# Hybrid layer: gated mixer branches, cross-attention over memory, and feed-forward

A Trainium2 kernel in Tile, and a series of changes to it. Each change is traced through the code, then its result is given.

The kernel runs a 512-token, 1024-wide layer as a list of jobs: most jobs name a weight block, which is loaded and split into a high and a low F32R part, and a body that multiplies it on the PE into one or more of eight PSUM banks (tags `mm`, `av`, `sc` and `tr`, two each). Attention heads, convolutions and norms are generators in `Background`; `tick` steps the first two in the queue as PE time passes, and `drain` steps all tasks of one name to their end. The code order of instructions is therefore the order in which bodies and generator steps are interleaved while the kernel is built. Tiles share slots by tag, for example three for `e`, two each for `qk`, `ck` and `fbias`, and one for `v`. Data dependences and slot releases order the engines; a few `tc.issue_after` edges add ordering only.

## The inputs

The reference program's inputs, by name, type and shape:

~~~text
x: float32 [1, 512, 1024]
mem: float32 [1, 256, 1024]
norm_mix_pre: float32 [1, 1024]
norm_mix_post: float32 [1, 1024]
w_in: float32 [1, 1024, 5640]
b_fgt: float32 [1, 8]
lam_q1: float32 [1, 64]
lam_k1: float32 [1, 64]
lam_q2: float32 [1, 64]
lam_k2: float32 [1, 64]
diff_norm: float32 [1, 128]
b_glu: float32 [1, 1024]
conv_dw: float32 [1, 31, 512]
conv_dw_b: float32 [1, 512]
conv_ln_g: float32 [1, 512]
conv_ln_b: float32 [1, 512]
sc_w: float32 [1, 3, 512]
w_branch: float32 [1, 4, 512, 1024]
w_gate: float32 [1, 1024, 4096]
b_gate: float32 [1, 4096]
w_out: float32 [1, 1024, 1024]
norm_x_pre: float32 [1, 1024]
norm_x_post: float32 [1, 1024]
norm_mem: float32 [1, 1024]
w_xq: float32 [1, 1024, 512]
w_xkv: float32 [1, 1024, 1024]
w_xo: float32 [1, 512, 1024]
norm_ffn_pre: float32 [1, 1024]
norm_ffn_post: float32 [1, 1024]
w_up: float32 [1, 1024, 5632]
ffn_dw: float32 [1, 3, 5632]
ffn_dw_b: float32 [1, 5632]
w_down: float32 [1, 2816, 1024]
~~~

## The kernel

This version passes the check below. Parts that the changes do not touch are left out, as marked.

~~~python
import math
from collections import deque
from contextlib import ExitStack
from types import SimpleNamespace
import concourse.bass as bass
import concourse.tile as tile
from concourse import mybir
from concourse._compat import with_exitstack
F32 = mybir.dt.float32
F32R = mybir.dt.float32r
AF = mybir.ActivationFunctionType
ALU = mybir.AluOpType
AX = mybir.AxisListType
PSUM = bass.MemoryType.PSUM
DRAM = bass.MemoryType.DRAM
P = 128
S = 512
D = 1024
NT = S // P
NK = D // P
BR = 512
HD = 64
MEM = 256
DFF = 2816
NF = DFF // P
EPS = 1e-6
WB = 2 * 520
LINE = 256
HALF_SHIFT = 16
BIG = -float(2.0 ** 100)
LAMBDA_INIT = 0.8 - 0.6 * math.exp(-0.3 * 0)
O_AQ, O_AK, O_AV, O_FQ, O_FK, O_FV, O_FG = 0, 512, 1024, 1536, 2048, 2560, 3072
O_CA, O_CG, O_SX, O_SB, O_SC = 3080, 3592, 4104, 4616, 5128
class Background:
# ... lines 35 to 37 left out
    def add(self, gen, name):
        self.queue.append([name, gen, 0.0])
    def step(self, task):
        try:
            cost, wait = next(task[1])
        except StopIteration:
            self.queue.remove(task)
            return 0.0
        task[2] = self.clock + wait
        return cost
    def tick(self):
        self.credit = min(self.credit + (self.clock - self.last) * self.rate, 4.0)
        self.last = self.clock
        for task in list(self.queue[:self.width]):
            while self.credit > 0 and task in self.queue and task[2] <= self.clock:
                self.credit -= self.step(task)
    def drain(self, name):
        while any(t[0] == name for t in self.queue):
            for task in [t for t in self.queue if t[0] == name][:self.width]:
                self.step(task)
@with_exitstack
def hybrid_layer(ctx: ExitStack, tc: tile.TileContext, a: dict, out: bass.AP):
    nc = tc.nc
    V, A, G, PE, SP = nc.vector, nc.scalar, nc.gpsimd, nc.tensor, nc.sync
    gp = ctx.enter_context(tc.tile_pool(name="g", bufs=1))
    psum = ctx.enter_context(tc.tile_pool(name="ps", bufs=4, space=PSUM))
    dram = ctx.enter_context(tc.tile_pool(name="dr", bufs=1, space=DRAM))
    turn_of = SimpleNamespace(n=0, shared=True)
    def bank(tag=None):
        if tag is None:
            turn_of.n += 1
            tag = "av" if turn_of.shared and turn_of.n % 2 else "mm"
        return psum.tile([P, 512], F32, tag=tag, name=f"ps_{tag}", bufs=2)
    def share(shared):
        return None, None, lambda: vars(turn_of).update(n=1, shared=shared)
    x_d, mem_d = a["x"][0], a["mem"][0]
# ... lines 74 to 76 left out
    ident = gp.tile([P, P], F32, name="ident")
# ... lines 78 to 80 left out
    nhalf = gp.tile([P, 8], F32, name="nhalf")
# ... lines 82 to 84 left out
    small = {n: gp.tile([P, k], F32, name=n) for n, k in (("lam", 1), ("bfg", 8), ("s_dn", 1))}
    ht_tiles = [gp.tile([P, NK, S], F32R, tag=n, name=n) for n in ("hth", "htl")]
    w_tiles, w_used = {}, {"wh": 0, "wl": 0}
    def space(pool, name, n):
        if n:
            pool.tile([P, n // 4], F32, name=name)
    for i in range(8):
        n = ("wh", "wl")[i % 2]
        w_tiles[n, i // 2] = gp.tile([P, WB], F32R, tag=f"{n}{i // 2}", name=n)
        if i == 0:
            small.update((n, gp.tile([P, k], F32, name=n)) for n, k in (("s_b_gate", 32), ("s_b_glu", 8), ("s_ln_g", 4)))
        elif i < 6:
            n = ("fz_raw", "fz", "fe", "fu", "fd")[i - 1]
            small[n] = gp.tile([P, NT * 8], F32, name=n)
            space(gp, f"gap{i}", -4 * WB % LINE - 128)
        elif i == 6:
            space(gp, f"gap{i}", -4 * WB % LINE)
    small.update((n, gp.tile([P, k], F32, name=n)) for n, k in (("cq", NT * 8), ("s_ln_b", 4)))
    space(gp, "gap7", 160)
    def weights_tile(kind):
        i = w_used[kind]
        w_used[kind] += 1
        return w_tiles.pop((kind, i), None) or gp.tile([P, WB], F32R, tag=f"{kind}{i % 4}", name=kind)
    def split(ps, hi, lo, scale=None):
        if scale is None:
            A.copy(hi, ps)
            V.tensor_tensor(lo, ps, hi.bitcast(F32), ALU.subtract)
        else:
            A.activation(hi, ps, AF.Copy if isinstance(scale, float) else AF.Identity, scale=scale)
            V.scalar_tensor_tensor(lo, ps, scale, hi.bitcast(F32), ALU.mult, ALU.subtract)
    def same(ins):
        return ins
    def load_raw(src, shape, order=same, more=False):
# ... lines 118 to 124 left out
        else:
            raw = gp.tile([P, WB], F32, tag="wr", name="wr", bufs=2)
        t = raw[:, :n]
        order(SP.dma_start(t.rearrange("p (k c) -> p k c", k=shape[1]) if len(shape) == 3 else t, src))
        return raw, shape
    def split_weights(raw, shape, low=V, order=same, shift=0):
        n = int(math.prod(shape[1:]))
        hi, lo = weights_tile("wh"), weights_tile("wl")
# ... lines 133 to 139 left out
        return view(hi), view(lo)
    def load_weights(src, shape, low=V, order=same, shift=0, more=False):
        return split_weights(*load_raw(src, shape, more=more), low, order, shift)
    def cols(w, c0, n=P, k0=0, nk=NK):
        return w[k0 * P:(k0 + nk) * P, c0:c0 + n].rearrange("(k p) c -> p k c", p=P), [P, nk, n]
    bg = Background(0.7, 2)
# ... lines 146 to 167 left out
    def matmul(ps, lhs, rhs, start, stop):
        PE.matmul(ps, lhs, rhs, start=start, stop=stop)
        bg.clock += max(int(math.prod(rhs.shape[1:])), 256) * 0.00042
    def transpose(ps, x, n=P):
        PE.transpose(ps, x, ident[:n, :n])
        bg.clock += 0.107
# ... lines 174 to 177 left out
    def channel_major(ps, w, act, sl=slice(0, S)):
        hi, lo = w
        nk = hi.shape[1]
        for k in range(nk):
            mm3(ps[:, sl], hi[:, k, :], lo[:, k, :], act[0][:, k, sl], act[1][:, k, sl], k == 0, k == nk - 1)
            if k == 3 < nk - 1:
                bg.tick()
# ... lines 185 to 192 left out
    def rstd_of(pool, parts, n=1):
        m = pool.tile([P, n], F32, tag="st_m", name="st_m", bufs=4)
        r = pool.tile([P, n], F32, tag="st_r", name="st_r", bufs=4)
        G.tensor_tensor(m, parts[0], eps[:, :n], ALU.add)
        for part in parts[1:]:
            G.tensor_tensor(m, m, part, ALU.add)
        G.tensor_tensor(r, m, nhalf[:, :n], ALU.pow)
        return r
    def normed(pool, x_t, gain, y_t, ends=None):
        ms = pool.tile([P, 1], F32, tag="st_s", name="st_s", bufs=4)
# ... lines 203 to 209 left out
        return y_t
    def to_channels(y_t, act, t):
        sl = slice(t * P, (t + 1) * P)
        for half in range(2):
# ... lines 214 to 218 left out
    def new_ht():
        if ht_tiles:
            return ht_tiles.pop(0), ht_tiles.pop(0)
        return (gp.tile([P, NK, S], F32R, tag="hth", name="hth"),
                gp.tile([P, NK, S], F32R, tag="htl", name="htl"))
    ht = new_ht()
    tc.swap_default_side()
    m1 = tc.tile_pool(name="m1", bufs=1)
    m1p = m1.__enter__()
    tc.swap_default_side()
    m2 = tc.tile_pool(name="m2", bufs=1)
    m2p = m2.__enter__()
    m2b = tc.tile_pool(name="m2b", bufs=1)
    m2bp = m2b.__enter__()
    def e4(dtype=F32):
        return m1p.tile([P, 2, S], dtype, tag="e", name="e", bufs=3)
# ... lines 235 to 239 left out
    gain_src = m2bp.tile([1, D], F32, tag="y8b", name="gain_src", bufs=2)
    keep(A.dma_start(gain_src, a["norm_mix_pre"]))
    gain_row = m1p.tile([P, D], F32, tag="pth", name="gain_row", bufs=2)
    keep(G.memset(gain_row[:, 512:], 0.0))
    ones = m1p.tile([P, P], F32, tag="fbias", name="ones", bufs=2)
# ... lines 245 to 250 left out
    xs = m1p.tile([P, NT, D], F32, tag="v", name="xs")
# ... lines 252 to 255 left out
    mask_a = gp.tile([P, S], F32, name="mask_a")
# ... lines 257 to 277 left out
    for i, plan in enumerate(plans):
        r_t = m1p.tile([P, P], F32, tag="fbias" if i == 2 else "ck", name=f"rows{i}", bufs=2)
# ... lines 280 to 294 left out
    for t in range(2):
        y_t = m1p.tile([P, D], F32, tag="ptl", name="nt", bufs=2)
        parts = [m1p.tile([P, 1], F32, tag=f"st_s{i}", name=f"st_s{i}", bufs=2) for i in range(2)]
# ... lines 298 to 306 left out
    wa = [m1p.tile([P, 6 * S], F32R, tag="qk", name="wa", bufs=2)[:, HALF_SHIFT:HALF_SHIFT + 4 * S].rearrange(
# ... lines 308 to 315 left out
    def gained(t, half):
        sl = slice(half * 512, half * 512 + 512)
        keep(V.scalar_tensor_tensor(y01[t][:, sl], xs[:, t, sl], r01[t], gain[half], ALU.mult, ALU.mult))
    def turn(t, half):
        ps = turned[t, half] = bank("av" if half else "tr")
        for k in range(4):
            keep(PE.transpose(ps[:, k * P:(k + 1) * P], y01[t][:, (half * 4 + k) * P:(half * 4 + k + 1) * P], ident))
    def place(t, half, i):
        return ht[i][:, half * 4:half * 4 + 4, t * P:(t + 1) * P]
    def high(t, half):
        keep(A.copy(place(t, half, 0), turned[t, half].rearrange("p (k c) -> p k c", k=4)))
    def low(t, half):
        keep(V.tensor_tensor(place(t, half, 1), turned[t, half].rearrange("p (k c) -> p k c", k=4),
                             place(t, half, 0).bitcast(F32), ALU.subtract))
# ... lines 330 to 368 left out
    for i in range(2):
        for p in range(3):
            first_half(i, p, w_g[i], glu[2:])
            if p == 2 - 2 * i:
                with tc.issue_after(casts[-1].ins):
                    y_t = normed(m1p, xs[:, 2 + i], gain, m1p.tile([P, D], F32, tag="ptl", name="nt", bufs=2))
                to_channels(y_t, ht, 2 + i)
    def pc(name, j=0, n=1):
        i, base = where[name]
        return par[i][:, base + j:base + j + n]
    def to_columns():
        for i, (r_t, n) in enumerate(rows):
            ps = bank("tr")
            transpose(ps[:, :n], r_t[:n, :], n)
            t = gp.tile([P, P], F32, name=f"par{i}")
# ... lines 384 to 398 left out
    class Sums:
        def __init__(self, w, pairs, tile, queue, name):
            self.w, self.tile, self.queue, self.held = w, tile, queue, {}
            self.pairs, self.dram = pairs, dram.tile([pairs * P, 2 * D], F32, name=name)
        def load(self, q):
            if q < self.pairs:
                self.held[q] = [self.tile() for _ in range(2)]
                for i, x in enumerate(self.held[q]):
                    self.queue.dma_start(x, self.w[(2 * q + i) * P:(2 * q + i + 1) * P, :])
        def add(self, q):
            (b11, b12), (b21, b22) = ((x[:, :S], x[:, S:]) for x in self.held[q])
            V.tensor_tensor(b22, b22, b12, ALU.subtract)
            V.tensor_tensor(b12, b12, b11, ALU.subtract)
            V.tensor_tensor(b11, b22, b11, ALU.add)
            V.tensor_tensor(b21, b21, b11, ALU.subtract)
        def store(self, q):
            for i, x in enumerate(self.held.pop(q)):
                self.queue.dma_start(self.dram[q * P:(q + 1) * P, i * D:(i + 1) * D], x)
# ... lines 417 to 431 left out
    SEVEN = {(0, 0): (("M1", 0), ("M6", 1)), (0, 1): (("M5", 2), ("M7", 3)),
# ... lines 433 to 437 left out
    def y8(dtype=F32R):
        return m2p.tile([P, 4, S], dtype, tag="y8", name="y8", bufs=2)
    def y8b():
        return m2bp.tile([P, 4, S], F32R, tag="y8b", name="y8b", bufs=2)
    acc = [m2p.tile([P, S], F32, tag=f"acc{m}", name=f"acc{m}") for m in range(NK)]
    y = {}
    def taps(dst, src, w, n):
        for k in range(n - 1):
            s = n - 1 - k
# ... lines 447 to 449 left out
    def c_jobs():
        st = {}
        def done(j, part, ps):
            if part == 0:
                st[j] = e4()
                A.activation(st[j][:, 0], ps, AF.Identity, bias=half["glu"][:, j:j + 1], scale=0.5)
                return
            e = st.pop(j)
            A.activation(e[:, 1], ps, AF.Tanh, bias=half["glu"][:, 4 + j:5 + j], scale=0.5)
            V.scalar_tensor_tensor(conv_u[:, j], e[:, 1], 1.0, e[:, 0], ALU.add, ALU.mult)
            bg.add(conv_task(j), "conv")
# ... lines 461 to 476 left out
                def body(hi, lo, j=j, part=part):
                    ps = bank()
                    channel_major(ps, (hi, lo), ht)
                    done(j, part, ps)
                yield *cols(w_in, (O_CG if part else O_CA) + j * P), body, V, keep if j == 2 else same
    def lam_task():
        keep(G.dma_start(bfg, a["b_fgt"][0].partition_broadcast(P)))
        e = e4()
        vec = e[:, 0, :6 * HD].rearrange("p (i c) -> p i c", i=6)
        for i in range(2):
            G.dma_start(vec[:, i, :], a[f"lam_q{i + 1}"][0].partition_broadcast(P))
            G.dma_start(vec[:, 2 + i, :], a[f"lam_k{i + 1}"][0].partition_broadcast(P))
        V.tensor_tensor(vec[:, 4:6], vec[:, 0:2], vec[:, 2:4], ALU.mult)
        prods = e[:, 1, 0:2]
        V.tensor_reduce(prods, vec[:, 4:6], AX.X, ALU.add)
        A.activation(prods, prods, AF.Exp)
        V.tensor_tensor(lam, prods[:, 0:1], prods[:, 1:2], ALU.subtract)
        V.tensor_scalar(lam, lam, LAMBDA_INIT, None, ALU.add)
        yield 0.5, 0.0
    conv_ends = []
    def conv_task(j):
# ... lines 498 to 502 left out
        for k in range(n - 1):
# ... lines 504 to 506 left out
            if k == n - 2:
                conv_ends.append(ins.ins)
            yield 0.66, 0.0
    def squares(dst, src, n):
        V.transpose(dst.rearrange("p (b n c) -> p n b c", b=4, c=32), src.rearrange("p (n b c) -> p n b c", b=4, c=32))
    def turn(dst, src, n, between, name, blocks_first=False):
        t = dram.tile([P, n * P], F32, name=name)
        if blocks_first:
            V.transpose(between, src)
        else:
            squares(between, src, n)
        yield 0.1 + 0.14 * n, 0.5
        G.dma_start(t, between)
        yield 0.0, 4.0
        form = t.rearrange("(i r) (b x) -> b r i x", r=32, b=4)
        for b in range(4):
            G.dma_start(dst[b * 32:b * 32 + 32].rearrange("r (i x) -> r i x", i=4), form[b])
        yield 0.0, 5.0
    def conv_norm_task():
        xn = m1p.tile([P, 5, S], F32, tag="qk", name="xn", bufs=2)
        tok, chan = (dram.tile([P, NT * S], F32, name=n) for n in ("conv_tok", "conv_chan"))
        yield 0.0, 2.0
        while len(conv_ends) < 4:
            yield 0.0, 0.5
        sq = conv_u.rearrange("p j c -> p (j c)").rearrange("p (b t j c) -> p j t b c", b=4, t=NT, j=4)
        for j in range(4):
            V.transpose(sq[:, j], conv_y[:, j].rearrange("p (t b c) -> p t b c", t=NT, b=4))
            yield 0.65, 0.0
        G.dma_start(tok, conv_u.rearrange("p j c -> p (j c)"))
        yield 0.0, 4.0
        form = tok.rearrange("(a r) (b x) -> b r a x", r=32, b=4)
        for b in range(4):
            G.dma_start(xn[b * 32:b * 32 + 32, :4], form[b])
        yield 0.0, 5.0
        tokens = xn[:, :4].rearrange("p a (t x) -> p t a x", t=NT)
        sq = conv_y.rearrange("p j c -> p (j c)").rearrange("p (a j t c) -> p t a j c", a=4, j=4, t=NT)
        for t in range(NT):
            st = m1p.tile([P, 6], F32, tag="bn6", name="bn6", bufs=2)
            mv = m1p.tile([P, 2], F32, tag="bn2", name="bn2", bufs=2)
            V.bn_stats(st, tokens[:, t])
            V.bn_aggr(mv, st)
            r = rstd_of(m1p, [mv[:, 1:2]])
            V.tensor_scalar(tokens[:, t], tokens[:, t], mv[:, 0:1], r, ALU.subtract, ALU.mult)
            yield 1.5, 0.0
        for t in range(NT):
            V.transpose(sq[:, t], tokens[:, t].rearrange("p a (j c) -> p a j c", j=4))
            yield 0.65, 0.0
        G.dma_start(chan, conv_y.rearrange("p j c -> p (j c)"))
        yield 0.0, 4.0
        form = chan.rearrange("(b r) (a x) -> a r b x", r=32, a=4)
        for a_ in range(4):
            G.dma_start(xn[a_ * 32:a_ * 32 + 32, :4], form[a_])
        yield 0.0, 5.0
        turned_y = xn[:, :4].rearrange("p b (j t c) -> p j t b c", j=4, t=NT)
        while "d" in y:
            yield 0.0, 2.0
        yield 0.0, 2.0
        y["c"] = (y8(), y8())
        for j in range(4):
            e = e4()
            one, two = (e[:, i].rearrange("p (t b c) -> p t b c", t=NT, b=4) for i in range(2))
            A.activation(one, turned_y[:, j], AF.Identity, bias=pc("ln_b", j), scale=pc("ln_g", j))
            A.activation(two, turned_y[:, j], AF.Tanh, bias=half["ln_b"][:, j:j + 1], scale=half["ln_g"][:, j:j + 1])
            V.scalar_tensor_tensor(e[:, 0], e[:, 1], 1.0, e[:, 0], ALU.add, ALU.mult)
            split(e[:, 0], y["c"][0][:, j], y["c"][1][:, j], 0.5)
            yield 1.4, 1.0
    def d_jobs():
# ... lines 574 to 597 left out
    def v_jobs(c0, dst):
        st = {}
        for kb in range(4):
            def body(hi, lo, kb=kb):
                if kb == 0:
                    st["ps"] = [bank() for _ in range(NT)]
                if kb == 3:
                    v = m1p.tile([P, 2, NT, BR], F32R, tag="v", name="v")
                    dst.append((v[:, 0], v[:, 1]))
                for t in range(NT):
                    sl = slice(t * P, (t + 1) * P)
                    for k in range(2):
                        kk = kb * 2 + k
                        mm3(st["ps"][t], ht[0][:, kk, sl], ht[1][:, kk, sl], hi[:, k], lo[:, k],
                            kk == 0, kk == NK - 1)
                    if kb == 3:
                        split(st["ps"][t], dst[0][0][:, t], dst[0][1][:, t])
            yield *cols(w_in, c0, BR, kb * 2, 2), body
    query_ends = {}
    def qk_jobs(cq, ck, j, then):
        st = {}
        rows = (slice(0, HD), slice(HD, P))
        def body_q(hi, lo):
            qk = st["qk"] = m1p.tile([P, 6, S], F32R, tag="qk", name="qk", bufs=2)
            for c, r in enumerate(rows):
                G.memset(qk[rows[1 - c], 4 + c].bitcast(F32), 0.0)
            ps = bank()
            channel_major(ps, (hi, lo), ht)
            for c, r in enumerate(rows):
                A.copy(qk[r, c], ps[r])
                low = V.tensor_tensor(qk[rows[1 - c], c], ps[r], qk[r, c].bitcast(F32), ALU.subtract)
            query_ends[cq, j] = low.ins
        def body_k(hi, lo):
            qk = st["qk"]
            ps = bank()
            channel_major(ps, (hi, lo), ht)
            for c, r in enumerate(rows):
                A.copy(qk[r, 2 + c], ps[r])
                A.copy(qk[rows[1 - c], 2 + c], ps[r])
                V.tensor_tensor(qk[r, 4 + c], ps[r], qk[r, 2 + c].bitcast(F32), ALU.subtract)
            then(qk)
        yield *cols(w_in, cq + j * P), body_q
        yield *cols(w_in, ck + j * P), body_k
    def scores(ps, qk, c, q0, w):
        q = slice(q0, q0 + P)
        matmul(ps[:, :w], qk[:, c, q], qk[:, 2 + c, :w], True, False)
        matmul(ps[:, :w], qk[:, c, q], qk[:, 4 + c, :w], False, True)
    def to_keys_major(e, n, pt_h, pt_l, local):
# ... lines 646 to 649 left out
        split(ps[:, :n * P].rearrange("p (k c) -> p k c", k=n), pt_h[:, :n, sl], pt_l[:, :n, sl])
    def values(ps, terms, pt, half):
        n = 2 * half + 2
        for kt in range(n):
# ... lines 654 to 658 left out
    def pt_tiles():
        return (m1p.tile([P, 4, 256], F32R, tag="pth", name="pth", bufs=2),
                m1p.tile([P, 4, 256], F32R, tag="ptl", name="ptl", bufs=2))
    def head_tile(tag):
        return m1p.tile([P, S], F32, tag=tag, name=f"head_{tag}", bufs=2)
    def a_task(h, qk, v):
        es, pt, av = {}, None, None
        for step in range(6):
            if step in (3, 5):
                if av is None:
                    av = bank("av")
                vh, vl = (x[:, :, h * P:(h + 1) * P] for x in v[0])
                values(av, lambda kt: ((vh[:, kt], 0), (vh[:, kt], 1), (vl[:, kt], 0)), pt, step // 2 - 1)
            cost = 0.0
            if 1 <= step <= 4:
                if step in (1, 3):
                    pt = pt_tiles()
                to_keys_major(es.pop(step - 1)[:, 0], step, pt[0], pt[1], (step - 1) % 2)
                cost += 0.1 + 0.15 * step
            if step < 4:
                qt, w = step, (step + 1) * P
                e = es[qt] = e4()
                st = m1p.tile([P, 8], F32, tag="st8", name="st8", bufs=4)
                for c in range(2):
                    ps = bank("sc")
                    scores(ps, qk, c, qt * P, w)
                    V.tensor_tensor_reduce(e[:, c, :w], ps[:, :w], mask_a[:, S - w:], scale=1.0,
                                           scalar=-3.0e38, op0=ALU.add, op1=ALU.max,
                                           accum_out=st[:, c:c + 1])
                V.tensor_scalar(st[:, 2:4], st[:, 0:2], -HD ** -0.5, None, ALU.mult)
                for c in range(2):
                    A.activation(e[:, c, :w], e[:, c, :w], AF.Exp, bias=st[:, 2 + c:3 + c],
                                 scale=HD ** -0.5, accum_out=st[:, 4 + c:5 + c])
                V.reciprocal(st[:, 6:8], st[:, 4:6])
                V.tensor_scalar(st[:, 7:8], st[:, 7:8], lam, None, ALU.mult)
                A.activation(e[:, 1, :w], e[:, 1, :w], AF.Copy, scale=st[:, 7:8])
                V.scalar_tensor_tensor(e[:, 0, :w], e[:, 0, :w], st[:, 6:7], e[:, 1, :w], ALU.mult,
                                       ALU.subtract)
                cost += 0.6 + 0.0035 * w
            if step == 5:
                o = head_tile("ck")
                A.copy(o, av)
            yield cost, 3.5
        sq = head_tile("fbias")
        x = head_tile("ck")
        yield from turn(x, o, NT, sq, f"head_tok{h}")
        A.activation(sq, x, AF.Square, scale=1.0 / math.sqrt(P))
        ms = m1p.tile([P, NT], F32, tag="ms4", name="ms4", bufs=2)
        V.tensor_reduce(ms, sq.rearrange("p (a t c) -> p t a c", a=4, t=NT), AX.XY, ALU.add)
        r = rstd_of(m1p, [ms], NT)
        x4 = x.rearrange("p (a t c) -> p a t c", a=4, t=NT)
        V.tensor_tensor(x4, x4, r.unsqueeze(1).unsqueeze(3).to_broadcast([P, 4, NT, 32]), ALU.mult)
        yield 1.5, 1.0
        o = head_tile("ck")
        sq = head_tile("fbias")
        yield from turn(o, x, NT, sq, f"head_chan{h}", True)
        if "a" not in y:
            y["a"] = (y8b(), y8b())
        z = head_tile("fbias")
        A.activation(z.rearrange("p (t b c) -> p t b c", t=NT, b=4), o.rearrange("p (b t c) -> p t b c", b=4, t=NT),
                     AF.Identity, scale=half["dn"])
        split(z, y["a"][0][:, h], y["a"][1][:, h])
        yield 0.6, 0.0
    crows = dram.tile([8, S], F32, name="crows")
    cq = small["cq"].rearrange("p (t h) -> p t h", t=NT)
    def vf_jobs(dst):
        ps, held = {}, []
        groups = ((0, 256), (256, 520))
        def products(kb, tokens):
            hi, lo = held[kb]
            for t in tokens:
                sl = slice(t * P, (t + 1) * P)
                for k in range(2):
                    kk = kb * 2 + k
                    for g, (c0, c1) in enumerate(groups):
                        mm3(ps[t, g][:, :c1 - c0], ht[0][:, kk, sl], ht[1][:, kk, sl], hi[:, k, c0:c1],
                            lo[:, k, c0:c1], kk == 0, kk == NK - 1)
        def done(t):
            for g in range(2):
                hs = slice(4 * g, 4 * g + 4)
                split(ps[t, g][:, :256].rearrange("p (h c) -> p h c", h=4), dst[0][:, t, hs, 0], dst[0][:, t, hs, 1])
            V.tensor_copy(dst[1][:, t], ps[t, 1][:, 256:264])
        for kb in range(4):
            def body(hi, lo, kb=kb):
                held.append((hi, lo))
                if kb == 0:
                    dst.append(m1p.tile([P, NT, 8, 2, HD], F32R, tag="v", name="v"))
                    dst.append(small["fz_raw"].rearrange("p (t h) -> p t h", t=NT))
                    ps.update({(t, g): bank(("mm", "av")[g]) for t in range(2) for g in range(2)})
                products(kb, (0, 1))
                if kb < 3:
                    return
                done(0)
                done(1)
                bg.tick()
                ps.update({(t, g): bank(("mm", "av")[g]) for t in range(2, 4) for g in range(2)})
                for b in range(4):
                    products(b, (2, 3))
                    bg.tick()
                done(2)
                done(3)
                forget_gates(dst[1])
            yield *cols(w_in, O_FV, BR + 8, kb * 2, 2), body
# ... lines 762 to 791 left out
    def f_task(p, qk, v):
# ... lines 793 to 796 left out
        for j in range(2):
            t = m1p.tile([P, S], F32, tag="ck", name="ck", bufs=2)
            G.dma_start(t, crows[2 * p + j:2 * p + j + 1, :].rearrange("a s -> (a s)").partition_broadcast(P))
            ck.append(t)
        yield 0.0, 2.0
        while p == 0 and (O_FQ, 1) not in query_ends:
            yield 0.0, 0.5
        es, pts, av = {}, None, None
        for step in range(6):
            if step in (3, 5):
                if av is None:
                    av = [bank("av"), bank("av")]
# ... lines 809 to 822 left out
            if step < 4:
                qt, w = step, (step + 1) * P
                e = es[qt] = e4()
                st = m1p.tile([P, 8], F32, tag="st8", name="st8", bufs=4)
                for j in range(2):
                    head = 2 * p + j
                    bias = m1p.tile([P, S], F32, tag="fbias", name="fbias", bufs=2)
                    G.tensor_scalar(bias[:, :w], ck[j][:, :w], -1.0, cq[:, qt, head:head + 1],
                                    ALU.mult, ALU.add)
                    G.affine_select(out=bias[:, w - P:w], in_=bias[:, w - P:w], pattern=[[-1, P]],
                                    compare_op=ALU.is_ge, fill=BIG, base=0, channel_multiplier=1)
                    ps = bank("sc")
                    scores(ps, qk, j, qt * P, w)
                    with tc.issue_after(query_ends[O_FQ, 1]) if p + step == 0 else ExitStack():
                        V.tensor_tensor_reduce(e[:, j, :w], ps[:, :w], bias[:, :w], scale=1.0,
                                               scalar=-3.0e38, op0=ALU.add, op1=ALU.max,
                                               accum_out=st[:, j:j + 1])
                V.tensor_scalar(st[:, 2:4], st[:, 0:2], -HD ** -0.5, None, ALU.mult)
                for j in range(2):
                    A.activation(e[:, j, :w], e[:, j, :w], AF.Exp, bias=st[:, 2 + j:3 + j],
                                 scale=HD ** -0.5, accum_out=st[:, 4 + j:5 + j])
                V.reciprocal(st[:, 6:8], st[:, 4:6])
# ... lines 845 to 857 left out
    def gate_blocks(n, key, dst=lambda m: acc[m], last=None):
        for m0 in range(0, NK, 2):
            st = {}
            def body_g(hi, lo, m, st=st):
                ps = bank()
                channel_major(ps, (hi, lo), ht)
                e = m2p.tile([P, S], F32, tag="ge", name="ge", bufs=2)
                A.activation(e, ps, AF.Tanh, bias=half["gate"][:, n * 8 + m:n * 8 + m + 1], scale=0.5)
                st[m] = e
            def body_b(hi, lo, m0=m0, st=st):
                for i in range(2):
                    m = m0 + i
                    ps = bank()
                    channel_major(ps, (hi[:, :, i * P:(i + 1) * P], lo[:, :, i * P:(i + 1) * P]), y[key])
                    e = st[m]
                    if n == first_branch:
                        V.scalar_tensor_tensor(acc[m], e, 1.0, ps, ALU.add, ALU.mult)
                    else:
                        V.scalar_tensor_tensor(e, e, 1.0, ps, ALU.add, ALU.mult)
                        V.tensor_tensor(dst(m), acc[m], e, ALU.add)
                    if last is not None:
                        last(m)
            for i in range(2):
                yield *cols(w_gate, n * D + (m0 + i) * P), lambda hi, lo, m=m0 + i, f=body_g: f(hi, lo, m)
            yield *cols(w_branch[n], m0 * P, 2 * P, 0, 4), body_b
    va, vf = [], []
    ns = SimpleNamespace()
    def then(f):
        return None, None, f
    def kv_blocks(p):
        return qk_jobs(O_FQ, O_FK, p, lambda qk: bg.add(f_task(p, qk, vf), "f"))
    def mixer_jobs():
        yield from c_jobs()
        yield then(lambda: bg.add(lam_task(), "lam"))
        yield from d_jobs()
        yield then(lambda: bg.add(conv_norm_task(), "conv"))
        wide = m1p.tile([P, NT, D], F32, tag="v", name="wide")
# ... lines 895 to 905 left out
        for f, q in ((out_sums.add, 2), (out_sums.add, 3)):
            yield next(vj)
            yield then(lambda f=f, q=q: f(q))
            yield then(lambda q=q: out_sums.store(q))
        yield from vj
        yield share(False)
        gc = gate_blocks(2, "c")
        for h, n in enumerate((0, 2, 4, 6)):
            yield from qk_jobs(O_AQ, O_AK, h, lambda qk, h=h: bg.add(a_task(h, qk, va), "a"))
            if n:
                yield then(lambda: bg.drain("conv"))
            for _ in range(n):
                yield next(gc)
        yield then(lambda: bg.drain("a"))
        yield from vf_jobs(vf)
        yield from kv_blocks(0)
        ga = gate_blocks(0, "a")
        for p in range(1, 4):
            yield from kv_blocks(p)
            for _ in range(4):
                yield next(ga)
        yield then(lambda: bg.drain("f"))
    def new_pool(name, right):
        if right:
            tc.swap_default_side()
        pool = tc.tile_pool(name=name, bufs=1, reuse_waits="tile")
# ... lines 932 to 937 left out
    def stage(tag, name):
        return ns.xm.tile([P, D], F32, tag=tag, name=name)
    def open_last_branch():
# ... lines 941 to 943 left out
        ns.mt = (ns.xm.tile([P, NK, MEM], F32R, tag="mth", name="mth"),
                 ns.xm.tile([P, NK, MEM], F32R, tag="mtl", name="mtl"))
        ns.kx = (ns.xm.tile([P, 4, MEM], F32R, name="kxh"), ns.xm.tile([P, 4, MEM], F32R, name="kxl"))
# ... lines 947 to 955 left out
    def mix_tile(tag, n, dtype=F32):
        return ns.mixp.tile([P, n, S // 2], dtype, tag=tag, name="mix")
# ... lines 958 to 972 left out
    def mem_task():
        for t in range(2):
            m_t = stage("s1", "m_t")
            G.dma_start(m_t, mem_d[t * P:(t + 1) * P, :])
            y_t = normed(ns.xm, m_t, [ns.gain], stage("s2", "mn"))
            if t == 0:
                space(ns.xm, "gap8", 96)
            yield 1.3, 3.0
            yield from turn(y_t, y_t, NK, m_t, f"mem_chan{t}")
            by_chan = y_t.rearrange("p (b k c) -> p k b c", b=4, k=NK)
            for i in range(2):
                ks = slice(i * 4, i * 4 + 4)
                split(by_chan[:, ks], *(x[:, ks, t * P:(t + 1) * P].rearrange("p k (b c) -> p k b c", b=4) for x in ns.mt))
                yield 0.7, 1.0
    def kx_jobs():
        for h in range(4):
            def body(hi, lo, h=h):
                ps = bank()
                channel_major(ps, (hi, lo), ns.mt, slice(0, MEM))
                split(ps[:, :MEM], ns.kx[0][:, h], ns.kx[1][:, h])
            yield *cols(w_xkv, h * P), body, V, same, HALF_SHIFT, True
    def vx_jobs():
        st = {}
        for kb in range(4):
            def body(hi, lo, kb=kb):
                if kb == 0:
                    st["ps"] = [bank() for _ in range(2)]
                for t in range(2):
# ... lines 1001 to 1005 left out
                    if kb == 3:
                        if t == 0:
                            ns.vx = (ns.work.tile([P, 2, BR], F32R, tag="mix_u", name="vxh"),
                                     ns.xm.tile([P, 2, BR], F32R, tag="s2", name="vxl"))
# ... lines 1010 to 1018 left out
    def half_norm(ps, gain, dst, i):
        sl = slice(i * 512, (i + 1) * 512)
        ms = ns.work.tile([P, 1], F32, tag=f"pm{i}", name=f"pm{i}", bufs=4)
        junk = ns.work.tile([P, 512], F32, tag="junk", name="junk", bufs=2)
# ... lines 1023 to 1025 left out
    def norm_task(t, ms, scaled, src, gain, act):
# ... lines 1027 to 1032 left out
        y_t = normed(ns.work, ns.out[t], [gain], ns.work.tile([P, D], F32, tag="nt", name="nt", bufs=2), ns.normed)
# ... lines 1034 to 1036 left out
    def load_x(t):
        if t < NT:
            ns.x[t] = ns.work.tile([P, D], F32, tag="xin", name="xin", bufs=2)
            G.dma_start(ns.x[t], x_d[t * P:(t + 1) * P, :])
    def open_mix_out():
# ... lines 1042 to 1044 left out
        ns.out = [resp.tile([P, D], F32, name=f"res{t}") for t in range(NT)]
        ns.work_, ns.work = new_pool("work", False)
        ns.mix_u = ns.work.tile([P, 2, S], F32, tag="mix_u", name="mix_u")
        ns.wide = gp.tile([P, NK // 2, D], F32, tag="hth", name="wide")
# ... lines 1049 to 1054 left out
    def mix_out_jobs():
# ... lines 1056 to 1061 left out
        def load(n):
            while len(raws) < min(n, len(jobs)):
                phase, q, job = jobs[len(raws)]
                if ns.wide is None:
                    raw = gp.tile([P, WB], F32, tag="wr", name="wr", bufs=2)[:, :D]
# ... lines 1067 to 1071 left out
        def weights(n):
# ... lines 1073 to 1076 left out
            return [(hi[:, c], lo[:, c]) for c in cuts],
        def products(n, ws, name=None, tokens=range(2)):
            phase, q, job = jobs[n]
            todo = [(m, a, q, w) for (m, a), w in zip(SEVEN[phase, job], ws)]
            if (phase, job) == (1, 1):
                todo = [(m, a, q + i, w) for m, a, *_ in todo for i, w in enumerate(ws)]
            for m, a, q, w in todo:
                if name in (None, m):
                    hi, lo = ns.mix_parts[phase, q]
                    for t in tokens:
                        sl = slice(t * P, (t + 1) * P)
                        mm3(banks[m][t], hi[:, a, sl], lo[:, a, sl], *w, q == 0, q == pairs - 1)
        def place(t, i):
            return ns.out[t][:, cuts[i]]
        def square(t, i, x):
            ms[t, i] = ns.work.tile([P, 1], F32, tag=f"pm{i}", name=f"pm{i}", bufs=4)
            junk = ns.work.tile([P, 512], F32, tag="junk", name="junk", bufs=2)
# ... lines 1094 to 1125 left out
        def body(n, ws):
            phase, q, job = jobs[n]
            if (q, job) == (0, 0):
                banks.update(seven_banks(phase))
            if n >= len(jobs) - 3:
                held.append((n, ws))
                if n == len(jobs) - 1:
                    ends()
                return
            products(n, ws)
            if phase == 0 and job:
                mix_split(1, q)
            if (phase, q) == (0, pairs - 1):
                middle(job)
# ... lines 1140 to 1142 left out
    def open_cross():
        close(ns.mix_)
        ns.xp_, ns.xp = new_pool("xp", True)
        ns.xq = (ns.xp.tile([P, 4, S], F32R, name="xqh"), ns.xp.tile([P, 4, S], F32R, name="xql"))
        ns.pt = {}
        ns.xp_gap = True
    def cross_task(h, half):
# ... lines 1150 to 1155 left out
        st = ns.xp.tile([P, 8], F32, tag="st8", name="st8", bufs=4)
        e = ns.xp.tile([P, 2, MEM], F32, tag="xe", name="xe", bufs=5)
# ... lines 1158 to 1172 left out
        pt = tuple(ns.xp.tile([P, 2, 2 * P], F32R, tag=n, name=n, bufs=4) for n in ("pth", "ptl"))
# ... lines 1174 to 1213 left out
    def open_cross_out():
        ns.ox = (ns.xm.tile([P, 4, S], F32R, tag="mth", name="oxh"),
                 ns.xm.tile([P, 4, S], F32R, tag="mtl", name="oxl"))
# ... lines 1217 to 1220 left out
    def cross_out_jobs():
        held = []
        for b in range(4):
            def body(hi, lo, b=b):
# ... lines 1225 to 1227 left out
                for t in range(NT):
# ... lines 1229 to 1231 left out
                    ms, o = [], ns.work.tile([P, D], F32, tag="xin", name="o", bufs=2)
# ... lines 1233 to 1243 left out
    def open_ffn():
# ... lines 1245 to 1250 left out
        ns.quart = [(ns.fp.tile([P, 4, S // 2], F32, tag=f"qa{q}", name="qa"),
                     ns.fp.tile([P, 3, S // 2], F32, tag=f"qb{q}", name="qb")) for q in range(NF // 2)]
        ns.post = ns.fp.tile([P, D], F32, name="g_ffn")
        G.dma_start(ns.post, a["norm_ffn_post"][0].partition_broadcast(P))
    def up_jobs():
        st, held = {}, []
        def done(j, i, ps):
            if i == 0:
                st[j] = ns.fp.tile([P, 2, S], F32, tag="c", name="c", bufs=2)
            c, ch = st[j], i * NF + j
            st["first"] = A.activation(c[:, i], ps, AF.Identity, bias=pc("fb", ch), scale=pc("fdw2", ch)).ins
            st["taps"] = taps(c[:, i], ps, lambda k: pc("fdw01", k * 44 + ch), 3).ins
            if i == 1:
                th = ns.fp.tile([P, S], F32, tag="th", name="th")
                A.activation(th, c[:, 0], AF.Tanh, scale=0.5)
                V.scalar_tensor_tensor(th, th, 1.0, c[:, 0], ALU.add, ALU.mult)
                x = ns.quart[j // 2]
                V.scalar_tensor_tensor(x[j % 2][:, 0:2].rearrange("p a b -> p (a b)"), th, 0.5, c[:, 1],
                                       ALU.mult, ALU.mult)
                if j % 2:
                    activation_sums(*x, G)
        for n in range(2 * NF):
            def body(hi, lo, n=n):
# ... lines 1274 to 1288 left out
                if n == 3:
# ... lines 1290 to 1293 left out
                    ns.sums = Sums(w_down, NF // 2, lambda: ns.fp.tile([P, D], F32, tag="dw", name="wp", bufs=4), A,
# ... lines 1295 to 1298 left out
    def down_jobs():
# ... lines 1300 to 1302 left out
        def load(n):
            while len(raws) < min(n, 2 * len(order)):
                (phase, q), job = order[len(raws) // 2], len(raws) % 2
                raw = ns.fp.tile([P, D], F32, tag="dw", name="dw", bufs=4)
# ... lines 1307 to 1311 left out
        def activations(phase, q):
            if (phase, q) == (0, 0):
                hi, lo = (gp.tile([P, WB], F32R, tag="wr", name="wr", bufs=2) for _ in range(2))
            elif (phase, q) == (1, pairs - 1):
                hi, lo = (ns.fp.tile([P, D], F32R, tag=f"qa{i}", name="a3") for i in range(2))
# ... lines 1317 to 1327 left out
        def weights(phase, q, job):
# ... lines 1329 to 1333 left out
            if (phase, job) == (1, 1):
                both = ns.fp.tile([P, D], F32R, tag=f"qa{q}", name="n4")
# ... lines 1336 to 1338 left out
            if (phase, q) == (1, pairs - 1):
                hi, lo = (ns.fp.tile([P, D], F32R, tag="dw", name="dwr", bufs=4) for _ in range(2))
# ... lines 1341 to 1343 left out
            return [(hi[:, i * half:(i + 1) * half], lo[:, i * half:(i + 1) * half]) for i in range(2)],
        def step(name, t, q, a, w, phase, cut=slice(0, S), ps=None):
            hi, lo = parts[phase, q]
            sl = slice(t * P, (t + 1) * P)
            first = 0 if ps is None else pairs - hold
            ps = banks[name][t] if ps is None else ps
            mm3(ps[:, cut], hi[:, a, sl], lo[:, a, sl], *(x[:, cut] for x in w), q == first, q == pairs - 1)
        def pair_tile(tag):
            return ns.fp.tile([P, 2, S], F32, tag=tag, name="o", bufs=2)
        def square(x, i, pieces=1):
            n, ms = S // pieces, []
            for c in range(pieces):
                ms.append(ns.fp.tile([P, 1], F32, tag=f"pm{i}", name=f"pm{i}", bufs=4))
                A.activation(ns.fp.tile([P, S], F32, tag="th", name="junk")[:, :n], x[:, c * n:(c + 1) * n], AF.Square,
# ... lines 1358 to 1361 left out
        def middle(job):
            if job == 0:
                m1 = gp.tile([P, WB], F32, tag="wr", name="wr", bufs=2)
# ... lines 1365 to 1372 left out
            z7 = parts["z7"] = ns.fp.tile([P, 2, S], F32, name="z7")
# ... lines 1374 to 1381 left out
            parts["z"] = z
        def result(t, i, x, dst, pieces=1):
            ms[t, i] = square(x, i, pieces)
            r = None
# ... lines 1386 to 1398 left out
        def ends():
# ... lines 1400 to 1416 left out
            spare = [ns.fp.tile([P, D], F32, tag="dw", name="o", bufs=4) for _ in range(2)]
            spare.append(gp.tile([P, WB], F32, tag="wr", name="wr", bufs=2)[:, :D])
            with tc.manual_schedule(engines={e.engine for e in (PE, V, A, G)}):
                for name, t, i, x in (("M4", 0, 0, z7), ("M4", 1, 0, z7), ("M2", 0, 0, m1), ("M3", 0, 1, u),
# ... lines 1421 to 1425 left out
                    r = result(token, i, whole(name, t, x[:, t], pieces), o, pieces)
                    if waiting and (name, t) != ("M2", 1):
                        deque(waiting, 0)
                        waiting = None
# ... lines 1430 to 1433 left out
        def body(phase, q, job, ws):
            if (q, job) == (0, 0):
                banks.update(seven_banks(phase))
            if phase and q >= pairs - hold:
                held.append((q, job, ws))
                if (q, job) == (pairs - 1, 1):
                    ends()
                return
            for (name, a), w in zip(SEVEN[phase, job], ws):
                for t in range(2):
                    step(name, t, q, a, w, phase)
            if (phase, q) == (0, pairs - 1):
                middle(job)
# ... lines 1447 to 1467 left out
_INS = ['x', 'mem', 'norm_mix_pre', 'norm_mix_post', 'w_in', 'b_fgt', 'lam_q1', 'lam_k1', 'lam_q2', 'lam_k2',
# ... lines 1469 to 1471 left out
def kernel(**inputs):
# ... lines 1473 to 1479 left out
    for name in _INS:
        v = _np.ascontiguousarray(inputs[name])
        arrays[f"in_{name}"] = v
        args[name] = nc.dram_tensor(f"in_{name}", v.shape, _mybir.dt.from_np(v.dtype), kind="ExternalInput").ap()
    out = nc.dram_tensor("out_0", (1, S, D), _mybir.dt.float32, kind="ExternalOutput").ap()
# ... lines 1485 to 1489 left out
~~~

## The check

Each version is built for the chip and then run in the instruction-level simulator with its race detector on. The run must end, and the outputs must be finite and agree with the reference within bounds. A version can fail by a data race (a PSUM bank conflict among them), a semaphore race, a deadlock, NaN or inf, wrong values, a read of memory that it has not written, or a refusal by the build. The simulator fills memory that was never written with NaN and refuses most reads of bytes that still belong to an earlier tile. Tile gives a tile its slot at its first write; tiles of one tag take their slots in the order in which the code first writes them, while other ready work may be reordered; a deadlock over slots is found when the kernel is built.

## Change 1, to the kernel above

~~~diff
--- before.py
+++ after.py
@@ -507,21 +507,6 @@
             if k == n - 2:
                 conv_ends.append(ins.ins)
             yield 0.66, 0.0
-    def squares(dst, src, n):
-        V.transpose(dst.rearrange("p (b n c) -> p n b c", b=4, c=32), src.rearrange("p (n b c) -> p n b c", b=4, c=32))
-    def turn(dst, src, n, between, name, blocks_first=False):
-        t = dram.tile([P, n * P], F32, name=name)
-        if blocks_first:
-            V.transpose(between, src)
-        else:
-            squares(between, src, n)
-        yield 0.1 + 0.14 * n, 0.5
-        G.dma_start(t, between)
-        yield 0.0, 4.0
-        form = t.rearrange("(i r) (b x) -> b r i x", r=32, b=4)
-        for b in range(4):
-            G.dma_start(dst[b * 32:b * 32 + 32].rearrange("r (i x) -> r i x", i=4), form[b])
-        yield 0.0, 5.0
     def conv_norm_task():
         xn = m1p.tile([P, 5, S], F32, tag="qk", name="xn", bufs=2)
         tok, chan = (dram.tile([P, NT * S], F32, name=n) for n in ("conv_tok", "conv_chan"))
@@ -659,8 +644,6 @@
     def pt_tiles():
         return (m1p.tile([P, 4, 256], F32R, tag="pth", name="pth", bufs=2),
                 m1p.tile([P, 4, 256], F32R, tag="ptl", name="ptl", bufs=2))
-    def head_tile(tag):
-        return m1p.tile([P, S], F32, tag=tag, name=f"head_{tag}", bufs=2)
     def a_task(h, qk, v):
         es, pt, av = {}, None, None
         for step in range(6):
@@ -696,28 +679,26 @@
                                        ALU.subtract)
                 cost += 0.6 + 0.0035 * w
             if step == 5:
-                o = head_tile("ck")
-                A.copy(o, av)
+                e = e4()
+                A.copy(e[:, 0], av)
             yield cost, 3.5
-        sq = head_tile("fbias")
-        x = head_tile("ck")
-        yield from turn(x, o, NT, sq, f"head_tok{h}")
-        A.activation(sq, x, AF.Square, scale=1.0 / math.sqrt(P))
+        ps = bank("tr")
+        for t in range(NT):
+            transpose(ps[:, t * P:(t + 1) * P], e[:, 0, t * P:(t + 1) * P])
+        A.activation(e[:, 1], ps, AF.Square, scale=1.0 / math.sqrt(P))
         ms = m1p.tile([P, NT], F32, tag="ms4", name="ms4", bufs=2)
-        V.tensor_reduce(ms, sq.rearrange("p (a t c) -> p t a c", a=4, t=NT), AX.XY, ALU.add)
+        V.tensor_reduce(ms, e[:, 1].rearrange("p (t c) -> p t c", t=NT), AX.X, ALU.add)
         r = rstd_of(m1p, [ms], NT)
-        x4 = x.rearrange("p (a t c) -> p a t c", a=4, t=NT)
-        V.tensor_tensor(x4, x4, r.unsqueeze(1).unsqueeze(3).to_broadcast([P, 4, NT, 32]), ALU.mult)
-        yield 1.5, 1.0
-        o = head_tile("ck")
-        sq = head_tile("fbias")
-        yield from turn(o, x, NT, sq, f"head_chan{h}", True)
+        V.tensor_tensor(e[:, 0].rearrange("p (t c) -> p t c", t=NT),
+                        ps.rearrange("p (t c) -> p t c", t=NT),
+                        r.unsqueeze(2).to_broadcast([P, NT, P]), ALU.mult)
+        yield 1.5, 3.5
+        ps2 = bank("tr")
+        for t in range(NT):
+            transpose(ps2[:, t * P:(t + 1) * P], e[:, 0, t * P:(t + 1) * P])
         if "a" not in y:
             y["a"] = (y8b(), y8b())
-        z = head_tile("fbias")
-        A.activation(z.rearrange("p (t b c) -> p t b c", t=NT, b=4), o.rearrange("p (b t c) -> p t b c", b=4, t=NT),
-                     AF.Identity, scale=half["dn"])
-        split(z, y["a"][0][:, h], y["a"][1][:, h])
+        split(ps2, y["a"][0][:, h], y["a"][1][:, h], half["dn"])
         yield 0.6, 0.0
     crows = dram.tile([8, S], F32, name="crows")
     cq = small["cq"].rearrange("p (t h) -> p t h", t=NT)
@@ -833,10 +814,9 @@
                                     compare_op=ALU.is_ge, fill=BIG, base=0, channel_multiplier=1)
                     ps = bank("sc")
                     scores(ps, qk, j, qt * P, w)
-                    with tc.issue_after(query_ends[O_FQ, 1]) if p + step == 0 else ExitStack():
-                        V.tensor_tensor_reduce(e[:, j, :w], ps[:, :w], bias[:, :w], scale=1.0,
-                                               scalar=-3.0e38, op0=ALU.add, op1=ALU.max,
-                                               accum_out=st[:, j:j + 1])
+                    V.tensor_tensor_reduce(e[:, j, :w], ps[:, :w], bias[:, :w], scale=1.0,
+                                           scalar=-3.0e38, op0=ALU.add, op1=ALU.max,
+                                           accum_out=st[:, j:j + 1])
                 V.tensor_scalar(st[:, 2:4], st[:, 0:2], -HD ** -0.5, None, ALU.mult)
                 for j in range(2):
                     A.activation(e[:, j, :w], e[:, j, :w], AF.Exp, bias=st[:, 2 + j:3 + j],
@@ -977,13 +957,9 @@
             y_t = normed(ns.xm, m_t, [ns.gain], stage("s2", "mn"))
             if t == 0:
                 space(ns.xm, "gap8", 96)
-            yield 1.3, 3.0
-            yield from turn(y_t, y_t, NK, m_t, f"mem_chan{t}")
-            by_chan = y_t.rearrange("p (b k c) -> p k b c", b=4, k=NK)
-            for i in range(2):
-                ks = slice(i * 4, i * 4 + 4)
-                split(by_chan[:, ks], *(x[:, ks, t * P:(t + 1) * P].rearrange("p k (b c) -> p k b c", b=4) for x in ns.mt))
-                yield 0.7, 1.0
+            yield 1.3, 8.0
+            to_channels(y_t, ns.mt, t)
+            yield 1.2, 0.0
     def kx_jobs():
         for h in range(4):
             def body(hi, lo, h=h):
~~~

The change replaces the DRAM round trips of `turn` in `a_task` and `mem_task` with PE transposes through `bank("tr")`, and drops the `tc.issue_after` in `f_task`. Two things are to be checked: whether the `e4()` tile that `a_task` keeps across yields leaves the other users of tag `e` a slot in code order, and whether `to_channels` fills the same part of `ns.mt` that the removed `split` calls filled.

`e4` gives tag `e` 3 slots. In `a_task` the read `to_keys_major(es.pop(step - 1)[:, 0], ...)` stands before `e = es[qt] = e4()` of the same step, so a head carries one tile over a yield. Step 4 pops the last score tile, and step 5 writes the new `e`, whose last readers are the transposes into `ps2`. `tick` and `drain` both take `[:self.width]`, which is 2, so two heads carry two tiles; `conv_norm_task` writes and reads its `e` within one step, in the third slot. `f_task` is queued after `bg.drain("a")`. `ps` and `ps2` each live between two yields, and the Trainium skill's PSUM page allows four 128-column transposes in one bank, since nothing accumulates.

The removed loop wrote `x[:, ks, t * P:(t + 1) * P]` for k 0-3 and 4-7. `to_channels` has `sl = slice(t * P, (t + 1) * P)` and `for half in range(2)`, and the kernel above already fills `ht` for t 2 and 3 with it. With t 0 and 1 it fills all 256 columns of `ns.mt`. Dropping `tc.issue_after` removes an ordering edge only; the data edges through `ps` and `bias` stay.

Verdict: it passes the check.

Result: the version passed the check.

## Change 2, to the kernel above

~~~diff
--- before.py
+++ after.py
@@ -51,8 +51,8 @@
         for task in list(self.queue[:self.width]):
             while self.credit > 0 and task in self.queue and task[2] <= self.clock:
                 self.credit -= self.step(task)
-    def drain(self, name):
-        while any(t[0] == name for t in self.queue):
+    def drain(self, name, done=lambda: False):
+        while not done() and any(t[0] == name for t in self.queue):
             for task in [t for t in self.queue if t[0] == name][:self.width]:
                 self.step(task)
 @with_exitstack
@@ -614,14 +614,14 @@
                         split(st["ps"][t], dst[0][0][:, t], dst[0][1][:, t])
             yield *cols(w_in, c0, BR, kb * 2, 2), body
     query_ends = {}
-    def qk_jobs(cq, ck, j, then):
+    def qk_jobs(cq, ck, j, then, tag=None):
         st = {}
         rows = (slice(0, HD), slice(HD, P))
         def body_q(hi, lo):
             qk = st["qk"] = m1p.tile([P, 6, S], F32R, tag="qk", name="qk", bufs=2)
             for c, r in enumerate(rows):
                 G.memset(qk[rows[1 - c], 4 + c].bitcast(F32), 0.0)
-            ps = bank()
+            ps = bank(tag)
             channel_major(ps, (hi, lo), ht)
             for c, r in enumerate(rows):
                 A.copy(qk[r, c], ps[r])
@@ -629,7 +629,7 @@
             query_ends[cq, j] = low.ins
         def body_k(hi, lo):
             qk = st["qk"]
-            ps = bank()
+            ps = bank(tag)
             channel_major(ps, (hi, lo), ht)
             for c, r in enumerate(rows):
                 A.copy(qk[r, 2 + c], ps[r])
@@ -661,6 +661,7 @@
                 m1p.tile([P, 4, 256], F32R, tag="ptl", name="ptl", bufs=2))
     def head_tile(tag):
         return m1p.tile([P, S], F32, tag=tag, name=f"head_{tag}", bufs=2)
+    heads_at = {}
     def a_task(h, qk, v):
         es, pt, av = {}, None, None
         for step in range(6):
@@ -676,6 +677,7 @@
                 to_keys_major(es.pop(step - 1)[:, 0], step, pt[0], pt[1], (step - 1) % 2)
                 cost += 0.1 + 0.15 * step
             if step < 4:
+                heads_at[h] = step
                 qt, w = step, (step + 1) * P
                 e = es[qt] = e4()
                 st = m1p.tile([P, 8], F32, tag="st8", name="st8", bufs=4)
@@ -698,6 +700,7 @@
             if step == 5:
                 o = head_tile("ck")
                 A.copy(o, av)
+                heads_at[h] = "values"
             yield cost, 3.5
         sq = head_tile("fbias")
         x = head_tile("ck")
@@ -742,16 +745,17 @@
             def body(hi, lo, kb=kb):
                 held.append((hi, lo))
                 if kb == 0:
-                    dst.append(m1p.tile([P, NT, 8, 2, HD], F32R, tag="v", name="v"))
-                    dst.append(small["fz_raw"].rearrange("p (t h) -> p t h", t=NT))
-                    ps.update({(t, g): bank(("mm", "av")[g]) for t in range(2) for g in range(2)})
+                    ps.update({(t, g): bank(("mm", "sc")[g]) for t in range(2) for g in range(2)})
                 products(kb, (0, 1))
                 if kb < 3:
                     return
+                bg.drain("a3", lambda: heads_at[3] == "values")
+                dst.append(m1p.tile([P, NT, 8, 2, HD], F32R, tag="v", name="v"))
+                dst.append(small["fz_raw"].rearrange("p (t h) -> p t h", t=NT))
                 done(0)
                 done(1)
                 bg.tick()
-                ps.update({(t, g): bank(("mm", "av")[g]) for t in range(2, 4) for g in range(2)})
+                ps.update({(t, g): bank(("mm", "sc")[g]) for t in range(2, 4) for g in range(2)})
                 for b in range(4):
                     products(b, (2, 3))
                     bg.tick()
@@ -885,7 +889,7 @@
     def then(f):
         return None, None, f
     def kv_blocks(p):
-        return qk_jobs(O_FQ, O_FK, p, lambda qk: bg.add(f_task(p, qk, vf), "f"))
+        return qk_jobs(O_FQ, O_FK, p, lambda qk: bg.add(f_task(p, qk, vf), "f"), None if p else "av")
     def mixer_jobs():
         yield from c_jobs()
         yield then(lambda: bg.add(lam_task(), "lam"))
@@ -908,16 +912,19 @@
             yield then(lambda f=f, q=q: f(q))
             yield then(lambda q=q: out_sums.store(q))
         yield from vj
-        yield share(False)
         gc = gate_blocks(2, "c")
         for h, n in enumerate((0, 2, 4, 6)):
-            yield from qk_jobs(O_AQ, O_AK, h, lambda qk, h=h: bg.add(a_task(h, qk, va), "a"))
+            yield from qk_jobs(O_AQ, O_AK, h, lambda qk, h=h: bg.add(a_task(h, qk, va), "a3" if h == 3 else "a"))
+            if n == 0:
+                yield share(False)
             if n:
                 yield then(lambda: bg.drain("conv"))
             for _ in range(n):
                 yield next(gc)
         yield then(lambda: bg.drain("a"))
+        yield then(lambda: bg.drain("a3", lambda: heads_at.get(3) in (3, "values")))
         yield from vf_jobs(vf)
+        yield then(lambda: bg.drain("a3"))
         yield from kv_blocks(0)
         ga = gate_blocks(0, "a")
         for p in range(1, 4):
~~~

The change starts `vf_jobs` while head 3's `a_task`, now named `a3`, is unfinished, and moves some products to other PSUM tags. Two things are to be checked: whether the new `v` tile is first written only after head 3's last read of `va` is in the code, and whether the `sc` banks that `vf_jobs` holds are never needed by an `a3` step that must come first.

Tag `v` of `m1` has 1 slot. Head 3 reads the old tile, `va`, through `values` in steps 3 and 5, and `heads_at[h] = "values"` stands after step 5's `A.copy(o, av)`. The body for `kb == 3` calls `bg.drain("a3", lambda: heads_at[3] == "values")` before the new `v` tile is made; its first write is in `done(0)`. Key 3 exists, because `mixer_jobs` first drains until `heads_at.get(3) in (3, "values")`, and heads 0 to 2 ended in `bg.drain("a")`. Every read of `va` therefore precedes that write in the code.

`a_task` asks for `bank("sc")` only under `if step < 4`. `heads_at[h] = step` opens that branch and the generator runs on to its yield, so the value 3 means that both score banks of the last such step are already written and read. `vf_jobs` then takes 2 `mm` and 2 `sc` banks, and `done(0)` and `done(1)` read them before the next four. Head 3 keeps its `av` bank. The final `bg.drain("a3")` ends its `ck` and `fbias` tiles before `kv_blocks(0)` queues `f_task`.

Verdict: it passes the check.

Result: the version passed the check.

## Change 3, on top of change 2

~~~diff
--- before.py
+++ after.py
@@ -924,11 +924,11 @@
         yield then(lambda: bg.drain("a"))
         yield then(lambda: bg.drain("a3", lambda: heads_at.get(3) in (3, "values")))
         yield from vf_jobs(vf)
-        yield then(lambda: bg.drain("a3"))
         yield from kv_blocks(0)
         ga = gate_blocks(0, "a")
         for p in range(1, 4):
             yield from kv_blocks(p)
+            yield then(lambda: bg.drain("a3"))
             for _ in range(4):
                 yield next(ga)
         yield then(lambda: bg.drain("f"))
~~~

The change moves `bg.drain("a3")` from before `kv_blocks(0)` into the loop, after `kv_blocks(p)`. Two things are to be checked: whether the `ck` and `fbias` tiles of head 3's `a_task` and of `f_task` can all get slots in the order in which their steps are interleaved, and whether head 3's part of `y["a"]` is written before any body of `ga` reads it.

Tags `ck` and `fbias` have 2 slots each. After `values`, head 3 owes waits of 3.5, 0.5, 4.0, 5.0, 1.0, 0.5 and 4.0, each rounded up to a tick, before its second `turn` loads `o`; then `z = head_tile("fbias")` reads `o`. `f_task(0)` is queued by `kv_blocks(0)` with ready time 0.0, and its first step loads two `ck` tiles. They take the slots of the first `o` and of `x`, which the two `turn` transposes have released. With three matmuls to an `mm3`, ticks come about 2.6 apart, so the load of the second `o` falls about 28 after `values`, while `f_task(0)` is queued at about 21. That load therefore comes after the two `ck` tiles: 0 of 2 slots free.

`f_task(0)` reads its `ck` tiles until step 3's `G.tensor_scalar`. Its steps wait for `query_ends[O_FQ, 1]`, set by `kv_blocks(1)`, and right behind that block the drain writes `z`. Later `bias` tiles stand behind `z` in `fbias`. The circle closes: `o` needs a `ck` slot, the slots need `bias`, `bias` follows `z`, and `z` needs `o`.

The other place holds: the drain precedes each `next(ga)`, so `y["a"]` would be written first. The `sc` banks and `qk` slots behind these steps never free.

Verdict: it deadlocks.

Result: the version deadlocked.

~~~text
DeadlockException: Deadlock detected!
Tile wide_5412 (needed by I-5423, InstDMACopy from kernel.py::425) is waiting for a slot of tag 'hth' of pool 'g' (bufs=1); all of that tag's slots are held by hth_74.
Tile qk_3958 (needed by I-3959, InstMemset from kernel.py::623) is waiting for a slot of tag 'qk' (without tag= or offset=, a tile's tag is its name) of pool 'm1' (bufs=2); all of that tag's slots are held by qk_3394, qk_3489.
Tile head_ck_3475 (needed by I-3567, InstDMACopy from kernel.py::523) is waiting for a slot of tag 'ck' of pool 'm1' (bufs=2); all of that tag's slots are held by ck_3479, ck_3481.
Tile wh_3867 (needed by I-3869, InstTensorCopy from kernel.py::138) is waiting for a slot of tag 'wh0' of pool 'g' (bufs=1); all of that tag's slots are held by wh_3550.
[cut]
~~~

## Change 4, on top of change 1

~~~diff
--- before.py
+++ after.py
@@ -548,10 +548,12 @@
         yield 0.0, 2.0
         y["c"] = (y8(), y8())
         for j in range(4):
+            ps = bank("tr")
+            for t in range(NT):
+                transpose(ps[:, t * P:(t + 1) * P], xn[:, t, j * P:(j + 1) * P])
             e = e4()
-            one, two = (e[:, i].rearrange("p (t b c) -> p t b c", t=NT, b=4) for i in range(2))
-            A.activation(one, turned_y[:, j], AF.Identity, bias=pc("ln_b", j), scale=pc("ln_g", j))
-            A.activation(two, turned_y[:, j], AF.Tanh, bias=half["ln_b"][:, j:j + 1], scale=half["ln_g"][:, j:j + 1])
+            A.activation(e[:, 0], ps, AF.Identity, bias=pc("ln_b", j), scale=pc("ln_g", j))
+            A.activation(e[:, 1], ps, AF.Tanh, bias=half["ln_b"][:, j:j + 1], scale=half["ln_g"][:, j:j + 1])
             V.scalar_tensor_tensor(e[:, 0], e[:, 1], 1.0, e[:, 0], ALU.add, ALU.mult)
             split(e[:, 0], y["c"][0][:, j], y["c"][1][:, j], 0.5)
             yield 1.4, 1.0
@@ -814,9 +816,10 @@
                                     compare_op=ALU.is_ge, fill=BIG, base=0, channel_multiplier=1)
                     ps = bank("sc")
                     scores(ps, qk, j, qt * P, w)
-                    V.tensor_tensor_reduce(e[:, j, :w], ps[:, :w], bias[:, :w], scale=1.0,
-                                           scalar=-3.0e38, op0=ALU.add, op1=ALU.max,
-                                           accum_out=st[:, j:j + 1])
+                    with tc.issue_after(query_ends[O_FQ, 1]) if p + step == 0 else ExitStack():
+                        V.tensor_tensor_reduce(e[:, j, :w], ps[:, :w], bias[:, :w], scale=1.0,
+                                               scalar=-3.0e38, op0=ALU.add, op1=ALU.max,
+                                               accum_out=st[:, j:j + 1])
                 V.tensor_scalar(st[:, 2:4], st[:, 0:2], -HD ** -0.5, None, ALU.mult)
                 for j in range(2):
                     A.activation(e[:, j, :w], e[:, j, :w], AF.Exp, bias=st[:, 2 + j:3 + j],
~~~

The change feeds the last loop of `conv_norm_task` from PE transposes of `xn` instead of `turned_y`, and puts `tc.issue_after` back in `f_task`. Two things are to be checked: whether `xn` has tokens on its partitions and channels along its rows when `transpose` reads it, and whether `query_ends[O_FQ, 1]` is set before the first `f_task` step looks it up.

The last write of `xn` before the loop is `G.dma_start(xn[a_ * 32:a_ * 32 + 32, :4], form[a_])`, the load from `chan`. It brings the normed data back with channels on partitions: `turned_y` views it as `"p b (j t c) -> p j t b c"`, and the removed activations applied `pc("ln_g", j)`, one value per partition, straight to that view. Tokens lay on the partitions only between the two DRAM trips, as `tokens`.

In `xn[:, t, j * P:(j + 1) * P]` the middle index is therefore b, and column q stands for t = q // 32, c = q % 32. After the transpose, `ps[q, 128*b + p]` holds channel p at token 128*(q // 32) + 32*b + q % 32, where channel q at token 128*b + p is due.

`query_ends` is in order: `while p == 0 and (O_FQ, 1) not in query_ends` still yields until `body_q` of `kv_blocks(1)` has set the key. The first place decides: gains and biases fall on token rows, `y["c"]` reaches `gate_blocks` transposed, and the output is finite but wrong.

Verdict: it gives wrong values.

Result: the version gave wrong values.

~~~text
output 0 (1, 512, 1024): relative error 5.114e-01 (under 2e-2 is asked for); farthest at (0, 392, 558): 3.389326810836792 for -2.0471630096435547
~~~

## Change 5, on top of change 2

~~~diff
--- before.py
+++ after.py
@@ -889,7 +889,7 @@
     def then(f):
         return None, None, f
     def kv_blocks(p):
-        return qk_jobs(O_FQ, O_FK, p, lambda qk: bg.add(f_task(p, qk, vf), "f"), None if p else "av")
+        return qk_jobs(O_FQ, O_FK, p, lambda qk: bg.add(f_task(p, qk, vf), "f"))
     def mixer_jobs():
         yield from c_jobs()
         yield then(lambda: bg.add(lam_task(), "lam"))
@@ -912,19 +912,16 @@
             yield then(lambda f=f, q=q: f(q))
             yield then(lambda q=q: out_sums.store(q))
         yield from vj
+        yield share(False)
         gc = gate_blocks(2, "c")
         for h, n in enumerate((0, 2, 4, 6)):
-            yield from qk_jobs(O_AQ, O_AK, h, lambda qk, h=h: bg.add(a_task(h, qk, va), "a3" if h == 3 else "a"))
-            if n == 0:
-                yield share(False)
+            yield from qk_jobs(O_AQ, O_AK, h, lambda qk, h=h: bg.add(a_task(h, qk, va), "a"))
             if n:
                 yield then(lambda: bg.drain("conv"))
             for _ in range(n):
                 yield next(gc)
         yield then(lambda: bg.drain("a"))
-        yield then(lambda: bg.drain("a3", lambda: heads_at.get(3) in (3, "values")))
         yield from vf_jobs(vf)
-        yield then(lambda: bg.drain("a3"))
         yield from kv_blocks(0)
         ga = gate_blocks(0, "a")
         for p in range(1, 4):
~~~

The change names every head's task `a` again, drains them all before `vf_jobs`, moves `share(False)` ahead of the heads, and drops the `av` tag in `kv_blocks`. Two things are to be checked: whether `heads_at[3]` exists and the `a3` drain left in `vf_jobs` ends, and whether the `mm` and `sc` banks held by `vf_jobs` are free of claims by other work.

`a_task` for head 3 sets `heads_at[3]` to 0, 1, 2, 3 in its score steps and to `"values"` in step 5. All four heads are queued as `"a"`, and the `bg.drain("a")` before `vf_jobs` steps until no such task is left. In the body for `kb == 3` the lambda finds key 3 holding `"values"`; `drain` tests `not done()` first, so its loop ends without a step. Every read of `va` is then ahead of the first write of the new `v` tile in `done(0)`.

Among the background tasks of the mixer, tag `sc` is asked for in `a_task` and `f_task`. The heads are over, and `f_task(0)` is queued only by `body_k` of `kv_blocks(0)`, so both banks are free for `ps[t, 1]`. Tag `mm` served `gc`, whose 12 jobs (2 + 4 + 6) all precede the drain. `vf_jobs` holds 2 + 2 banks; `done(0)` and `done(1)` read them before the next four are taken, and `done(2)` and `done(3)` before `kv_blocks(0)`. With `share(False)` ahead of the heads, each `bank()` there is `mm`, leaving the two `av` banks to two heads.

Verdict: it passes the check.

Result: the version passed the check.
